# A change to a kernel

A Trainium2 kernel in raw Bass. Each change is traced through the code before it is run; then its result is given, and at the end why.

## The inputs

From the reference program:

~~~python
D_MODEL = 2048
BATCH = 1
SEQ = 512
DEPTH = 2
N_MIXERS = 4
MIX_WIDTH = D_MODEL
GROUP_WIDTH = MIX_WIDTH // N_MIXERS
HEAD_DIM = 128
N_HEADS = GROUP_WIDTH // HEAD_DIM
GLA_DK = HEAD_DIM // 2
GLA_DV = HEAD_DIM
GLA_RANK = 16
GLA_GATE_NORM = 16.0
GLA_CHUNK = 64
SWA_KV_HEADS = N_HEADS // 2
SWA_WINDOW = 128
DIFF_DQK = HEAD_DIM // 2
DIFF_BLOCK = 128
GDN_CONV = 4
GDN_CHUNK = 64
NORM_EPS = 1e-6
PROJ_SIZES = (
    N_HEADS * GLA_DK, N_HEADS * GLA_DK, N_HEADS * GLA_DV, GLA_RANK, GROUP_WIDTH,
    N_HEADS * HEAD_DIM, SWA_KV_HEADS * HEAD_DIM, SWA_KV_HEADS * HEAD_DIM, GROUP_WIDTH,
    N_HEADS * 2 * DIFF_DQK, N_HEADS * 2 * DIFF_DQK, N_HEADS * HEAD_DIM, GROUP_WIDTH,
    3 * GROUP_WIDTH, N_HEADS, N_HEADS, GROUP_WIDTH,
)
PROJ_WIDTH = 7192
kernel_name = "hybrid_parallel_heads_gla_swa_diff_gdn"
_drawn_inputs = setup_inputs
def setup_inputs(seed: int = 0) -> dict:
    key = jax.random.key(seed)
    ks = jax.random.split(key, 20)
    f32 = jnp.float32
    nrm = lambda k, shape: jax.random.normal(k, shape, f32)
    dt = jnp.exp(jax.random.uniform(ks[17], (DEPTH, N_HEADS), f32) * (math.log(0.1) - math.log(0.001)) + math.log(0.001))
    return {
        'x': nrm(ks[0], (BATCH, SEQ, D_MODEL)),
        'norm_g': 1.0 + 0.02 * nrm(ks[1], (DEPTH, D_MODEL)),
        'w_in': nrm(ks[2], (DEPTH, D_MODEL, PROJ_WIDTH)) * D_MODEL ** -0.5,
        'w_out': nrm(ks[3], (DEPTH, MIX_WIDTH, D_MODEL)) * MIX_WIDTH ** -0.5,
        'gla_w_lr2': nrm(ks[4], (DEPTH, GLA_RANK, N_HEADS * GLA_DK)) * GLA_RANK ** -0.5,
        'gla_b_lr2': 0.1 * nrm(ks[5], (DEPTH, N_HEADS * GLA_DK)),
        'gla_norm_g': 1.0 + 0.02 * nrm(ks[6], (DEPTH, GLA_DV)),
        'swa_q_norm_g': 1.0 + 0.02 * nrm(ks[7], (DEPTH, HEAD_DIM)),
        'swa_k_norm_g': 1.0 + 0.02 * nrm(ks[8], (DEPTH, HEAD_DIM)),
        'swa_sinks': nrm(ks[9], (DEPTH, N_HEADS)),
        'diff_q_norm_g': 1.0 + 0.02 * nrm(ks[10], (DEPTH, DIFF_DQK)),
        'diff_k_norm_g': 1.0 + 0.02 * nrm(ks[11], (DEPTH, DIFF_DQK)),
        'diff_lambda': 0.1 * nrm(ks[12], (DEPTH, 4, DIFF_DQK)),
        'diff_subln_g': 1.0 + 0.02 * nrm(ks[13], (DEPTH, HEAD_DIM)),
        'gdn_conv_w': nrm(ks[14], (DEPTH, GDN_CONV, 3 * GROUP_WIDTH)) * GDN_CONV ** -0.5,
        'gdn_A_log': jnp.log(jax.random.uniform(ks[15], (DEPTH, N_HEADS), f32, 1.0, 16.0)),
        'gdn_dt_bias': dt + jnp.log(-jnp.expm1(-dt)),
        'gdn_norm_g': 1.0 + 0.02 * nrm(ks[16], (DEPTH, HEAD_DIM)),
    }
def setup_inputs(seed=0):
    import zlib
    import numpy as np
    out = dict(_drawn_inputs(seed))
    spreads = {}
    factors = {'gla_b_lr2': 3.2,
     'gla_norm_g': 6.782,
     'swa_q_norm_g': 8.0,
     'swa_k_norm_g': 8.0,
     'diff_q_norm_g': 8.0,
     'diff_k_norm_g': 8.0,
     'diff_lambda': 4.35,
     'diff_subln_g': 8.0,
     'gdn_norm_g': 7.168,
     'swa_sinks': 64.0}
    for name, (base, spread) in spreads.items():
        noise = np.random.default_rng([zlib.crc32(name.encode()), seed]).standard_normal(out[name].shape)
        drawn = base * np.exp(spread * noise) if base else spread * noise
        out[name] = __import__('jax').numpy.asarray(drawn.astype(out[name].dtype))
    for name, factor in factors.items():
        out[name] = (out[name] * factor).astype(out[name].dtype)
    return out
~~~

## The kernel

This version passes the check below. Parts that the changes do not touch are left out, as marked.

~~~python
import math
from contextlib import ExitStack
import concourse.bass as bass
import numpy as np
from concourse import mybir
F32 = mybir.dt.float32
F32R = mybir.dt.float32r
U8 = mybir.dt.uint8
ALU = mybir.AluOpType
ACT = mybir.ActivationFunctionType
AX = mybir.AxisListType
P = 128
# ... lines 13 to 16 left out
HEADS, HD, DK = 4, 128, 64
CH = 64
# ... lines 19 to 23 left out
OFF = dict(aq=0, av=512, alr=1024, az=1040, bq=1552, bkv=2064, bz=2576, cq=3088, ck=3600, cv=4112, cz=4624,
           dq=5136, dk=5648, dv=6160, dbeta=6672, da=6676, dz=6680)
# ... lines 26 to 38 left out
SLOT = dict(dq=4, dk=5, dv=8, dz=3, bz=4, az=5, aq=6, av=7, bq=11, bkv=9, cq=3, ck=11, cv=12, cz=5)
# ... lines 40 to 43 left out
CONV = dict(dq=10, dk=11, dv=12)
# ... lines 45 to 52 left out
BLK = 32
GAP = 9
class Steps:
    def __init__(self, sem, steps, before=0):
        self.sem, self.steps, self.before = sem, steps, before
# ... lines 58 to 72 left out
    return [fmt + x for x in out] if fmt else out
T = range(TILES)
H = range(HEADS)
SUBST = range(BLK - 2, 0, -1)
TWOS = range(TILES // 2)
def gdn_pe():
    out = []
# ... lines 80 to 86 stand in the diff
def gdn_act():
    out = []
    for u in TWOS:
        a, b = 2 * u, 2 * u + 1
        out += [f"{t}.{x}" for t in (a, b) for x in "sqk ex lnk rk irk".split()]
# ... lines 92 to 98 stand in the diff
    out = ["0.kn", "1.kn"] + [f"{t}.dx{h}" for t in (0, 1) for h in H]
    for u in TWOS:
        a, b = 2 * u, 2 * u + 1
        out += [f"{a}.{x}" for x in "red ke nb ei".split()]
# ... lines 103 to 114 stand in the diff
        out += [f"{b}.{x}" for x in "rn0 rn1 rn2 rn qs".split()] + [f"{a}.redo", f"{a}.mo"] + ([f"{a+2}.kn"] if u + 1 < len(TWOS) else []) + [f"{b}.w"]
        out += [f"{a}.{x}" for x in y] + ([f"{b}.s{x}" for x in ("0", "1", "2", "")] if b < TILES - 1 else [])
        out += [f"{b}.o"] + ([f"{b+2}.dx{h}" for h in H] + [f"{b+2}.kn"] if u + 1 < len(TWOS) else [])
    return out + [f"{TILES-1}.{x}" for x in ["redo", "mo"] + y]
QUADS = range(P // BLK)
def gla_pe():
    out = []
# ... lines 122 to 124 left out
def gla_act():
    out = []
    for t in T:
        out += [f"{t}.{x}" for x in "abs e l eb enb gate".split()]
        out += [f"{m}.{x}" for m in ([t - 1] if t else []) + ([t] if t == TILES - 1 else []) for x in "sqo0 sqo1 lno ro".split()]
    return out
def gla_dve():
    out = []
    for t in T:
        out += [f"{t}.{x}" for x in "g gh gl qd ki".split() + [f"qk{r}{c}" for r in QUADS for c in QUADS]]
        out += [f"{t}.d{j}{c}" for j in range(2) for c in QUADS] + [f"{t}.at0", f"{t}.at1"]
        out += ([f"{t-1}.redo"] + [f"{t-1}.y{h}" for h in H] if t else [])
        out += [f"{t}.{x}" for x in ("u0 s00 s01 u1 s10 s11" if t < TILES - 1 else "u0 s00 s01").split()]
        out += [f"{t}.g3"]
    return out + [f"{TILES-1}.{x}" for x in "redo y0 y1 y2 y3".split()]
def swa_pe():
    out = []
    for t in T:
        out += ([f"{t-1}.pv"] if t else []) + [f"{t}.{x}" for x in "s0 s1 pt0 pt1".split()]
    return out + [f"{TILES-1}.pv"]
def swa_act():
    return [f"{t}.{x}" for t in T for x in ("gate p0 p1 p2 p3 es" if t else "gate p0 p1 p2 p3 es PT0").split()]
def swa_dve():
    out = []
    for t in T:
        out += [f"{t}.{x}" for x in ("b0 b1 b2 b3" if t == 0 else "b0 b1 b2 b3 cm").split()]
        out += [f"{t}.{x}" for x in "mx mxs nm es g3 den rd".split()]
        out += [f"{t}.{x}" for x in ("PT1 y0 y1 y2 y3" if t == 0 else "PTp PTo y0 y1 y2 y3").split()]
    return out
TURNED = "k0 k1".split()
NORM_ACT = "ck lnc rc".split()
NORM_DVE = "redc ck".split()
SWA_NORM_ACT = names("sq", T) + ["lnq", "rq", "sk", "lnk", "rk"] + names("gq", H) + names("sc", T) + ["lnc", "rc"]
# ... lines 158 to 191 left out
def hybrid_trunk(nc, x, wstream, wsmall, pcol, prow, wlr, cf, masks, out, rows, hops):
    ctx = ExitStack()
    with ctx:
# ... lines 195 to 207 left out
        general = sb("general", [P, 2, GW])
# ... lines 209 to 232 left out
        def unit(n, k):
            return slot(n)[:, k].rearrange("p (h c) -> p h c", h=HEADS)
        gen = [general[:, i].rearrange("p (h c) -> p h c", h=HEADS) for i in range(2)]
        ident = cf_sb[:, 0:128]
        upto, after, upto_all, after_all = (cf_sb[:, 128 * i:128 * i + 128] for i in range(1, 5))
# ... lines 238 to 251 left out
        banks = ctx.enter_context(nc.psum_tensor("mix", [P, 4, GW], F32))
        mix = [banks[:, i] for i in range(4)]
        mh = [m.rearrange("p (h c) -> p h c", h=HEADS) for m in mix]
        U = dict(S=unit(8, 0), W=unit(8, 1), R=(unit(8, 3), unit(7, 3)), QS=(unit(8, 2), gen[1]),
                 KE=(unit(9, 0), unit(9, 1)), QK=(unit(9, 2), unit(9, 3)), NT=(unit(7, 0), unit(7, 1)),
                 EX=(unit(6, 0), unit(6, 1)), EI=(unit(6, 2), unit(6, 3)), TT=(unit(13, 0), unit(13, 1)))
        U["QN"] = U["EI"] + (gen[1], unit(9, 1))
        U["SQ"] = slot(13)[:, 2:4].rearrange("p a (h c) -> p (a h) c", h=HEADS)
        two_tt = slot(13)[:, 0:2].rearrange("p a (h c) -> p (a h) c", h=HEADS)
# ... lines 261 to 275 stand in the diff
                   redo=general[:, 0, 64 * i + 28:64 * i + 32], mo=general[:, 0, 64 * i + 32:64 * i + 36])
              for i in range(2)]
        s12 = slot(12).rearrange("p a b -> p (a b)")
        s13 = slot(13).rearrange("p a b -> p (a b)")
        V = dict(T0=s12[:, 128:384], G=s12[:, 384:640], EB=s12[:, 640:896],
                 ENB=s13[:, 512:768], EBT=s12[:, 0:128].rearrange("p (j q c) -> p j q c", j=2, q=2),
                 QD=s13[:, 0:256], KI=s13[:, 256:512],
                 GH=halves[:, 0:256], GL=halves[:, 256:512], UPTO=halves[:, 512:640],
                 QKT=(s12[:, 1536:2048], s12[:, 1024:1536]), GATE=unit(13, 3), SQO=gen[1], AT=gen[0],
# ... lines 285 to 287 left out
        W = dict(QT=slot(QT_SLOT), KT=s6[:, 0:1024].rearrange("p (g n) -> p g n", g=2), GATE=unit(6, 3),
# ... lines 289 to 294 left out
        Z = dict(S=((f10[0], f10[1]), (f10[2], f10[3])), WT=(unit(4, 0), unit(4, 1)), OS=unit(4, 2), SQO=unit(4, 3),
# ... lines 296 to 298 left out
                 GATE=unit(13, 0))
# ... lines 300 to 356 left out
        CONV_DVE = Steps(sem("conv_dve"), [x for c in ("dq", "dk", "dv") for b in range(5)
                                           for x in ([f"{c}{b}{s}" for s in ("t2", "t1", "t0")] if b < 4 else []) +
                                           ([f"{c}{b-1}mul"] if b else [])])
        CONV_ACT = Steps(sem("conv_act"), [x for c in ("dq", "dk", "dv")
                                           for x in [f"{c}{b}t3" for b in range(4)] + [f"{c}{b}" for b in range(4)]])
        D_PE = Steps(sem("gdn_pe"), gdn_pe())
        D_ACT = Steps(sem("gdn_act"), gdn_act())
        D_DVE = Steps(sem("gdn_dve"), gdn_dve())
# ... lines 365 to 460 left out
        def _(pe):
# ... lines 462 to 482 left out
            def project(l, q, kt0, kts, act_kt, turned=False, ahead=None, mixer=None, stages=1, skip=0,
                        spread=1.0, last_of=True):
                slots_n, given = int(spread * 2 * (kts - skip)), 0
                for k in range(kts):
# ... lines 487 to 494 left out
                    for b in range(4):
                        if k == 0:
                            pe.wait_ge(acc_free, acc_free_value(l, q, b))
                        c = slice(b * P, b * P + P)
# ... lines 499 to 515 left out
                assert not mixer or given == stages
                if mixer and last_of:
                    for _ in mixer:
                        pass
            def gdn(l):
                q, k, v = (slot(CONV[c]) for c in ("dq", "dk", "dv"))
                def quarters():
                    for x in range(2):
# ... lines 524 to 530 stand in the diff
                    last.then_inc(D_PE.sem, D_PE.one(step))
                def dve_at(step):
                    pe.wait_ge(D_DVE.sem, D_DVE.at(l, step))
                def act_at(step):
                    pe.wait_ge(D_ACT.sem, D_ACT.at(l, step))
                def products(t, bank, lhsT, rhs, step):
                    for h in H:
                        last = nc.tensor.matmul(mh[bank][:, h], lhsT[:, h], rhs[:, h], start=True, stop=True)
                    done(f"{t}.{step}", last)
                for u in TWOS:
                    a, b = 2 * u, 2 * u + 1
                    ka, qa, kb, qb = (s[:, :, t * P:t * P + P] for t in (a, b) for s in (k, q))
                    if u:
                        dve_at(f"{a-1}.o")
# ... lines 545 to 551 left out
                    products(a, 0, ka, qa, "kq")
                    products(b, 1, kb, qb, "kq")
                    yield
                    for _ in range(GAP):
                        yield
                    dve_at(f"u{u}.in{P // BLK - 1}")
                    plain()
                    for x, n, h, js, j, rs_, r, ns in quarters():
# ... lines 560 to 571 stand in the diff
                                                start=True, stop=True)
                    done(f"u{u}.q", last)
# ... lines 574 to 603 stand in the diff
                    dve_at(f"{a}.w")
                    products(a, 1, U["KE"][0], U["W"], "s")
                    products(a, 0, U["QK"][0], U["W"], "o")
                    yield
                    dve_at(f"{a}.s")
                    products(b, 2, kb, U["S"], "ks")
                    products(b, 3, qb, U["S"], "qs")
                    yield
                    dve_at(f"{a}.o")
                    dve_at(f"{b}.rn")
                    products(b, 0, U["TT"][1], U["R"][1], "tr")
                    yield
                    dve_at(f"{b}.w")
# ... lines 617 to 620 left out
            def gla(l, t):
# ... lines 622 to 624 left out
                else:
                    pe.wait_ge(D_DVE.sem, D_DVE.at(l, f"{TILES-1}.y3"))
                pe.wait_ge(wlr_in, l * 16 + 16)
                nc.tensor.matmul(mix[1][:, 0:256], smT[:, t * P:t * P + P], wlr_sb[:, :],
# ... lines 629 to 631 left out
                for part in ("GH", "GL"):
                    last = nc.tensor.matmul(mix[0][:, 0:256], V["UPTO"], V[part],
# ... lines 634 to 637 left out
                def from_state(t):
                    pe.wait_ge(A_DVE.sem, A_DVE.at(l, f"{t}.s11" if t < TILES - 1 else f"{t}.s01"))
                    for h in H:
                        b, p = slice(DK * (h % 2), DK * (h % 2) + DK), h // 2
                        for j in range(2):
                            r = slice(CH * j, CH * j + CH)
                            last = nc.tensor.matmul(mh[3 - h % 2][r, h ^ 1], V["QKT"][t % 2][b, P * p + CH * j:P * p + CH * j + CH],
# ... lines 645 to 668 left out
                if t:
                    pe.wait_ge(A_DVE.sem, A_DVE.at(l, f"{t-1}.y3"))
# ... lines 671 to 676 left out
            def swa(l, t):
# ... lines 678 to 693 left out
                else:
                    yield
                    pe.wait_ge(A_DVE.sem, A_DVE.at(l, f"{TILES-1}.y3"))
# ... lines 697 to 700 left out
                else:
                    pe.wait_ge(B_DVE.sem, B_DVE.at(l, f"{t-1}.y3"))
# ... lines 703 to 712 left out
                for i in range(2):
# ... lines 714 to 716 left out
                    last.then_inc(B_PE.sem, B_PE.one(f"{t}.pt{i}"))
# ... lines 718 to 721 left out
            def dif(l, t):
# ... lines 723 to 726 left out
                def long_scores(g):
# ... lines 728 to 731 left out
                    else:
                        pe.wait_ge(B_DVE.sem, B_DVE.at(l, f"{TILES-1}.y3"))
# ... lines 734 to 761 left out
                        last = nc.tensor.transpose(mh[2][:, h], Z["S"][h // 2][0][:, 256 * (h % 2):256 * (h % 2) + P],
                                                   ident)
# ... lines 764 to 810 left out
            def turn_y(l):
                pe.wait_ge(C_DVE.sem, C_DVE.at(l, "0.y3"))
# ... lines 813 to 869 left out
        def _(act):
# ... lines 871 to 913 left out
            def w_hi_first(g):
# ... lines 915 to 918 left out
                for k in range(2):
                    if g == 0:
                        act.wait_ge((first_raw_in, raw_in[0])[k], 16)
                    nc.scalar.activation(w_hi[:, g % HI, k], w_raw[:, g % RAW, k], ACT.Copy).then_inc(hi_made, 1)
# ... lines 923 to 937 left out
            for l in range(DEPTH):
# ... lines 939 to 982 left out
                nc.scalar.activation(decs[:, :, :, :].rearrange("p a t h -> p (a t h)"), mix[3][:, 0:48], ACT.Exp) \
# ... lines 984 to 986 left out
                conv_gate("dv")
# ... lines 988 to 990 left out
                def out_scale(t):
                    mo = gs[t % 2]["mo"]
                    act.wait_ge(D_DVE.sem, D_DVE.at(l, f"{t}.mo"))
                    nc.scalar.activation(mo, mo, ACT.Ln).then_inc(D_ACT.sem, D_ACT.one(f"{t}.lno"))
                    act.wait_ge(D_ACT.sem, D_ACT.at(l, f"{t}.lno"))
                    nc.scalar.activation(mo, mo, ACT.Exp, scale=-0.5).then_inc(D_ACT.sem, D_ACT.one(f"{t}.ro"))
                def gdn():
                    w = lambda st, step: act.wait_ge(st.sem, st.at(l, step))
                    s = lambda step: (D_ACT.sem, D_ACT.one(step))
                    def natural(t):
                        G = gs[t % 2]
                        w(D_DVE, f"{t}.kn")
                        nc.scalar.activation(U["SQ"][:, 4:8], U["KE"][t % 2], ACT.Square).then_inc(*s(f"{t}.sqk"))
                        w(D_DVE, f"{t}.dx3")
                        nc.scalar.activation(U["EX"][t % 2], U["EX"][t % 2], ACT.Exp).then_inc(*s(f"{t}.ex"))
                        w(D_DVE, f"{t}.red")
                        nc.scalar.activation(G["lnk"], G["ss"][:, 4:8], ACT.Ln, bias=eps_t[:, :]) \
                            .then_inc(*s(f"{t}.lnk"))
                        w(D_ACT, f"{t}.lnk")
                        nc.scalar.activation(G["rk"], G["lnk"], ACT.Exp, scale=-1.0).then_inc(*s(f"{t}.rk"))
                        nc.scalar.activation(G["irk"], G["lnk"], ACT.Exp, scale=0.5).then_inc(*s(f"{t}.irk"))
                    def q_squares(t):
                        w(D_DVE, f"{t}.qn")
                        nc.scalar.activation(U["QN"][t], U["QN"][t], ACT.Square).then_inc(*s(f"{t}.sqq"))
                    for u in TWOS:
                        a, b = 2 * u, 2 * u + 1
                        natural(a)
                        yield
                        natural(b)
                        yield
                        for t in (a, b):
                            x = t % 2
                            w(D_DVE, f"{t}.nt3")
# ... lines 1024 to 1031 stand in the diff
                        yield
                        for i in range(GAP):
                            yield
                            if u == 0 and i < TILES:
                                if i == 0:
# ... lines 1037 to 1053 stand in the diff
                        w(D_DVE, f"{a}.o")
                        nc.scalar.activation(U["W"], U["QS"][0], ACT.Square).then_inc(*s(f"{a}.sqo"))
                        yield
                        yield
                        out_scale(a)
                        yield
                        w(D_DVE, f"{b}.o")
                        nc.scalar.activation(U["W"], U["QS"][1], ACT.Square).then_inc(*s(f"{b}.sqo"))
                        yield
                delta = gdn()
                for c, n in GDN_STAGES.items():
                    for _ in range(n - 1):
                        next(delta)
                    if c == "bz":
                        act.wait_ge(D_DVE.sem, D_DVE.at(l, f"{TILES-1}.g3"))
                    if c == "aq":
                        act.wait_ge(D_DVE.sem, D_DVE.at(l, f"{TILES-1}.qk"))
# ... lines 1071 to 1084 left out
                for t in T:
# ... lines 1086 to 1088 left out
                    nc.scalar.activation(V["T0"], mix[1][:, 0:256], ACT.Abs).then_inc(*s("abs"))
# ... lines 1090 to 1094 left out
                    nc.scalar.activation(V["EB"], mix[0][:, 0:256], ACT.Exp, scale=1.0 / 16).then_inc(*s("eb"))
                    nc.scalar.activation(V["ENB"], mix[0][:, 0:256], ACT.Exp, scale=-1.0 / 16).then_inc(*s("enb"))
# ... lines 1097 to 1100 left out
                    for m in ([t - 1] if t else []) + ([t] if t == TILES - 1 else []):
# ... lines 1102 to 1105 left out
                        for i in range(2):
                            nc.scalar.activation(V["SQO"][:, i::2], mh[3 - i][:, 1 - i::2], ACT.Square) \
                                .then_inc(A_ACT.sem, A_ACT.one(f"{m}.sqo{i}"))
                        act.wait_ge(A_DVE.sem, A_DVE.at(l, f"{m}.redo"))
                        nc.scalar.activation(sa, ss[:, 0:4], ACT.Ln, bias=eps_t[:, :], scale=1.0 / HD) \
                            .then_inc(A_ACT.sem, A_ACT.one(f"{m}.lno"))
                        act.wait_ge(A_ACT.sem, A_ACT.at(l, f"{m}.lno"))
                        nc.scalar.activation(sa, sa, ACT.Exp, scale=-0.5).then_inc(A_ACT.sem, A_ACT.one(f"{m}.ro"))
# ... lines 1114 to 1168 left out
                def hop_back(t):
                    act.wait_ge(hop_out, 32 * (TILES * l + t + 1))
                    for i, c in enumerate(("cq", "ck")):
                        for r in range(P // BLK):
                            to = (ws[:, :], slot(SLOT[c])[:, t])[i]
# ... lines 1174 to 1182 left out
                act.wait_ge(A_DVE.sem, A_DVE.at(l, f"{TILES-1}.y3"))
# ... lines 1184 to 1224 left out
                act.wait_ge(B_DVE.sem, B_DVE.at(l, f"{TILES-1}.y3"))
# ... lines 1226 to 1236 left out
                def dif_scale(t):
                    act.wait_ge(C_DVE.sem, C_DVE.at(l, f"{t}.redo"))
                    nc.scalar.activation(stat[:, 44:48], ss[:, 0:4], ACT.Ln, bias=eps_t[:, :], scale=1.0 / HD) \
                        .then_inc(C_ACT.sem, C_ACT.one(f"{t}.lno"))
                    act.wait_ge(C_ACT.sem, C_ACT.at(l, f"{t}.lno"))
                    nc.scalar.activation(stat[:, 44:48], stat[:, 44:48], ACT.Exp, scale=-0.5) \
                        .then_inc(C_ACT.sem, C_ACT.one(f"{t}.ro"))
                for t in back:
# ... lines 1245 to 1269 left out
                    if t == 0:
                        w(C_PE, "t")
                        nc.scalar.activation(Z["WTS"][:, 0:HEADS], mh[2], ACT.Copy).then_inc(*s("wT"))
# ... lines 1273 to 1281 left out
                    nc.scalar.activation(Z["SQO"], Z["OS"], ACT.Square).then_inc(*s("sqo"))
# ... lines 1283 to 1300 left out
        def _(dve):
# ... lines 1302 to 1356 left out
            def gate(St, l, t, Zs, tmp):
                dve.wait_ge({id(D_DVE): D_ACT, id(A_DVE): A_ACT, id(B_DVE): B_ACT, id(C_DVE): C_ACT}[id(St)].sem,
# ... lines 1359 to 1379 left out
            for l in range(DEPTH):
# ... lines 1381 to 1397 left out
                dve.tensor_tensor(smT[0:SMALL_ROWS, :], mix[0][0:SMALL_ROWS, :], rrow[0:SMALL_ROWS, :], ALU.mult).then_inc(*si("smT"))
# ... lines 1399 to 1424 left out
                def decayed(t):
                    for h in H:
                        dve.tensor_scalar(U["EX"][t % 2][:, h], unit(5, t)[:, h], glog[:, t, h:h + 1], 0.0,
                                          ALU.subtract, ALU.min).then_inc(D_DVE.sem, D_DVE.one(f"{t}.dx{h}"))
# ... lines 1429 to 1439 left out
                gw = lambda st, step: dve.wait_ge(st.sem, st.at(l, step))
                gi = lambda step: (D_DVE.sem, D_DVE.one(step))
                def turned_tile(c, t, dst, step):
                    src = slot(CONV[c])[:, :, t * P:t * P + P].rearrange("p h (r c) -> p h r c", c=BLK)
                    for r in range(P // BLK):
                        for f in range(P // BLK):
                            rs_, fs = slice(BLK * r, BLK * r + BLK), slice(BLK * f, BLK * f + BLK)
                            last = dve.transpose(dst[rs_, :, fs], src[fs, :, r])
                    last.then_inc(*gi(f"{t}.{step}"))
# ... lines 1449 to 1487 left out
                dve.memset(two_tt, 0.0).then_inc(*si("zero_tt"))
# ... lines 1489 to 1491 left out
                def gdn_mean(t):
                    G = gs[t % 2]
                    gw(D_ACT, f"{t}.sqo")
                    dve.reduce_sum(G["redo"], U["W"], AX.X).then_inc(*gi(f"{t}.redo"))
                    gw(D_DVE, f"{t}.redo")
                    dve.scalar_tensor_tensor(G["mo"], G["redo"], 1.0 / HD, G["cq"], ALU.mult, ALU.add) \
                        .then_inc(*gi(f"{t}.mo"))
                def gdn_out(t):
# ... lines 1500 to 1502 left out
                    for h in H:
                        dve.scalar_tensor_tensor(gz[:, h], U["QS"][t % 2][:, h], gs[t % 2]["mo"][:, h:h + 1], gz[:, h],
                                                 ALU.mult, ALU.mult).then_inc(*gi(f"{t}.y{h}"))
                def sums_of(t):
                    G, x = gs[t % 2], t % 2
                    gw(D_ACT, f"{t}.sqk")
                    dve.reduce_sum(G["ss"][:, 4:8], U["SQ"][:, 4:8], AX.X).then_inc(*gi(f"{t}.red"))
                    if t < TILES - 1:
                        gw(S_ACT, "decs")
                        dve.tensor_tensor(U["KE"][x], U["KE"][x], cols(decs[:, 1, t]), ALU.mult) \
                            .then_inc(*gi(f"{t}.ke"))
                def q_sums(t):
                    G = gs[t % 2]
                    gw(D_ACT, f"{t}.sqq")
                    dve.reduce_sum(G["ss"][:, 0:4], U["QN"][t], AX.X).then_inc(*gi(f"{t}.redq"))
                    gw(D_DVE, f"{t}.redq")
                    dve.tensor_scalar(G["cq"], G["ss"][:, 0:4], EPS, EPS * HD, ALU.add, ALU.mult) \
                        .then_inc(*gi(f"{t}.cq"))
                def gates_of(t):
                    G, x = gs[t % 2], t % 2
                    gw(D_ACT, f"{t}.irk")
                    dve.tensor_tensor(G["nb"], nbeta[:, t], G["rk"], ALU.mult).then_inc(*gi(f"{t}.nb"))
                    dve.tensor_tensor(U["EI"][x], U["EX"][x], heads(upto_all), ALU.mult).then_inc(*gi(f"{t}.ei"))
                def gram(t):
# ... lines 1527 to 1529 left out
                    for h in H:
                        dve.scalar_tensor_tensor(U["NT"][x][:, h], mh[2 + x][:, h], G["nb"][:, h:h + 1],
                                                 U["EX"][x][:, h], ALU.mult, ALU.mult).then_inc(*gi(f"{t}.nt{h}"))
                def masked(t):
                    gw(D_PE, f"{t}.kq")
                    gw(D_DVE, f"{t}.ei")
                    dve.tensor_tensor(U["QK"][t % 2], mh[t % 2], U["EI"][t % 2], ALU.mult).then_inc(*gi(f"{t}.qk"))
                def values_of(t):
                    R = U["R"][t % 2]
                    gw(D_DVE, f"{t}.vn")
                    dve.scalar_tensor_tensor(R, R, 1.0 if t else -1.0, cols(gs[t % 2]["irk"]),
                                             ALU.mult, ALU.mult).then_inc(*gi(f"{t}.r"))
                def old_state(t):
                    R = U["R"][t % 2]
                    gw(D_PE, f"{t}.ks")
                    gw(D_DVE, f"{t}.r")
                    for h in H:
                        dve.scalar_tensor_tensor(R[:, h], mh[2][:, h], decs[:, 0, t, h:h + 1], R[:, h],
                                                 ALU.mult, ALU.subtract).then_inc(*gi(f"{t}.{('rn0', 'rn1', 'rn2', 'rn')[h]}"))
                    gw(D_PE, f"{t}.qs")
                    dve.tensor_tensor(U["QS"][t % 2], mh[3], cols(decs[:, 0, t]), ALU.mult).then_inc(*gi(f"{t}.qs"))
                def new_values(t):
                    gw(D_PE, f"{t}.tr")
                    dve.tensor_tensor(U["W"], mh[0], cols(gs[t % 2]["nb"]), ALU.mult).then_inc(*gi(f"{t}.w"))
                def new_state(t):
                    gw(D_PE, f"{t}.s")
                    if t:
                        for h in H:
                            dve.scalar_tensor_tensor(U["S"][:, h], U["S"][:, h], decs[:, 2, t, h:h + 1], mh[1][:, h],
                                                     ALU.mult, ALU.add).then_inc(*gi(f"{t}.{('s0', 's1', 's2', 's')[h]}"))
                    else:
                        dve.tensor_copy(U["S"], mh[1]).then_inc(*gi(f"{t}.s"))
                def outputs(t):
                    gw(D_PE, f"{t}.o")
                    if t:
                        gw(D_DVE, f"{t}.qs")
                        dve.tensor_tensor(U["QS"][t % 2], mh[0], U["QS"][t % 2], ALU.add).then_inc(*gi(f"{t}.o"))
                    else:
                        dve.tensor_copy(U["QS"][0], mh[0]).then_inc(*gi(f"{t}.o"))
                def block_inverse(u):
                    gw(D_ACT, f"{2*u+1}.cut{P // BLK - 1}")
                    dve.tensor_tensor(N_blk, N_blk, after_blk.unsqueeze(1).broadcast_to([P, 8, BLK]), ALU.mult) \
                        .then_inc(*gi(f"u{u}.up"))
                    gw(D_DVE, f"u{u}.up")
                    dve.tensor_tensor(Y_blk, N_blk, diag_blk.unsqueeze(1).broadcast_to([P, 8, BLK]), ALU.add) \
                        .then_inc(*gi(f"u{u}.first"))
                    done = "first"
                    for i in SUBST:
                        n = BLK - 1 - i
                        gw(D_DVE, f"u{u}.{done}")
                        nc.vector.stream_shuffle(row_blk[:, :, 0:n], Y_blk[:, :, i + 1:], [i] * BLK) \
                            .then_inc(*gi(f"u{u}.row{i}"))
                        gw(D_DVE, f"u{u}.row{i}")
                        dve.tensor_tensor(part_blk[:, :, 0:n], row_blk[:, :, 0:n],
                                          N_blk[:, :, i:i + 1].broadcast_to([P, 8, n]), ALU.mult) \
                            .then_inc(*gi(f"u{u}.part{i}"))
                        gw(D_DVE, f"u{u}.part{i}")
                        dve.tensor_tensor(Y_blk[:, :, i + 1:], part_blk[:, :, 0:n], Y_blk[:, :, i + 1:], ALU.add) \
                            .then_inc(*gi(f"u{u}.sum{i}"))
                        done = f"sum{i}"
                    gw(D_DVE, f"u{u}.{done}")
                    for i in range(P // BLK):
                        r, c = slice(BLK * i, BLK * i + BLK), BLK * i % CH
                        dve.transpose(X2_cols[r, :, c:c + BLK], Y_blk[r]).then_inc(*gi(f"u{u}.in{i}"))
                gw(CONV_DVE, "dv3mul")
                for u in TWOS:
                    a, b = 2 * u, 2 * u + 1
                    sums_of(a)
                    gates_of(a)
                    if u:
                        gdn_mean(a - 1)
                    sums_of(b)
                    dve.memset(X2_cols, 0.0).then_inc(*gi(f"u{u}.xi"))
                    gates_of(b)
                    gram(a)
# ... lines 1605 to 1610 stand in the diff
                    if u:
                        gdn_out(a - 1)
# ... lines 1613 to 1629 stand in the diff
                        old_state(a)
                    new_values(a)
                    new_state(a)
                    outputs(a)
                    if u + 1 < len(TWOS):
                        decayed(a + 2)
                    q_sums(a)
# ... lines 1637 to 1639 left out
                    if u + 1 < len(TWOS):
                        turned_tile("dk", a + 2, U["KE"][0], "kn")
# ... lines 1642 to 1646 left out
                    if u + 1 < len(TWOS):
                        decayed(b + 2)
                        turned_tile("dk", b + 2, U["KE"][1], "kn")
                gdn_mean(TILES - 1)
                gdn_out(TILES - 1)
                dve.wait_ge(D_DVE.sem, D_DVE.at(l, f"{TILES-1}.y3"))
                dve.memset(V["S"][:, 0], 0.0).then_inc(A_DVE.sem, A_DVE.one("zero_s"))
                dve.memset(V["AT"], 0.0).then_inc(A_DVE.sem, A_DVE.one("zero_a"))
                dve.tensor_copy(V["UPTO"], upto).then_inc(A_DVE.sem, A_DVE.one("upto"))
                def swa_queries():
# ... lines 1657 to 1662 left out
                    for r in range(P // BLK):
                        for f in range(P // BLK):
                            rs_, fs = slice(BLK * r, BLK * r + BLK), slice(BLK * f, BLK * f + BLK)
# ... lines 1666 to 1694 left out
                def turn_bz(t, rows):
                    dve.wait_ge(B_DVE.sem, B_DVE.at(l, f"{t}.y3"))
# ... lines 1697 to 1716 left out
                def outputs(t):
                    gz = slot(SLOT["az"])[:, t].rearrange("p (h c) -> p h c", h=HEADS)
                    dve.wait_ge(A_ACT.sem, A_ACT.at(l, f"{t}.ro"))
# ... lines 1720 to 1723 left out
                for t in T:
# ... lines 1725 to 1742 left out
                    for r in QUADS:
                        for c in QUADS:
                            rows, cs = slice(BLK * r, BLK * r + BLK), slice(BLK * c, BLK * c + BLK)
                            dve.transpose(turned[cs, :, rows], both[rows, :, cs]).then_inc(*s(f"qk{r}{c}"))
# ... lines 1747 to 1761 left out
                    for j in range(2 if t < TILES - 1 else 1):
# ... lines 1763 to 1765 left out
                        dve.tensor_tensor(new, mh[j][:, 0:2], old, ALU.add).then_inc(*s(f"u{j}"))
# ... lines 1767 to 1818 left out
                for t in T:
# ... lines 1820 to 1858 left out
                    else:
                        dve.tensor_copy(W["PT"][:, 2:4, 0:P],
                                        mix[1][:, :].rearrange("p (h c) -> p h c", h=2)[:, :, 0:P]).then_inc(*s("PT1"))
# ... lines 1862 to 1873 left out
                def turn_cz(t):
                    dve.wait_ge(C_DVE.sem, C_DVE.at(l, f"{t}.y3"))
# ... lines 1876 to 1897 left out
                def dif_sum(t):
                    dve.wait_ge(C_ACT.sem, C_ACT.at(l, f"{t}.sqo"))
                    dve.reduce_sum(ss[:, 0:4], Z["SQO"], AX.X).then_inc(C_DVE.sem, C_DVE.one(f"{t}.redo"))
                def dif_out(t):
                    gz = slot(SLOT["cz"])[:, t].rearrange("p (h c) -> p h c", h=HEADS)
                    dve.wait_ge(C_ACT.sem, C_ACT.at(l, f"{t}.ro"))
# ... lines 1904 to 1907 left out
                for t in back:
# ... lines 1909 to 1916 left out
                                dve.scalar_tensor_tensor(Z["S"][g][m][:, 256 * i:256 * i + n],
                                                         dist[:, 384 - P * t:384 - P * t + n], -SLOPES_C[h],
                                                         mix[2 * g + m][:, 256 * i:256 * i + n], ALU.mult, ALU.add) \
# ... lines 1920 to 1934 left out
                            dve.scalar_tensor_tensor(Z["S"][g][0][:, c], Z["S"][g][1][:, c], stat[:, 24 + h:25 + h],
                                                     Z["S"][g][0][:, c], ALU.mult, ALU.add).then_inc(*s(f"w{h}"))
# ... lines 1937 to 2000 left out
                    dve.tensor_tensor(Z["OS"], mh[3], cols(stat[:, 16:24:2]), ALU.mult).then_inc(*s("os"))
# ... lines 2002 to 2092 left out
~~~

## The check

Each version is built for the chip and then run in the instruction-level simulator with its race detector on. The run must end, and the outputs must be finite and agree with the reference within bounds. A version can fail by a data race, a semaphore race, a deadlock, NaN or inf, wrong values, a read of memory that it has not written, or a refusal by the build. The simulator fills memory that was never written with NaN and refuses most reads of bytes that still belong to an earlier tile. The race detector takes semaphore waits and drains, with what follows from them, as order. Queue order serves between TensorE's matmuls and transposes, except in the row-tile case below; on another engine it does not order a compute instruction's write after an earlier compute instruction's read, whatever the distance. It also counts as data races, when nothing orders them, two engines on one PSUM bank and 32-partition quadrant, reads included; two matmuls from different row tiles of one tiling mode into one bank and quadrant; and two Pool instructions in which different Q7 cores both read or both write the same 16 partitions, the cores being counted from each operand's start partition. A wait on an engine's compute instruction covers its earlier compute instructions. Most reads of SBUF or PSUM bytes last written under another tensor's name are refused, padding included.

## Change 1, to the kernel above

~~~diff
--- before.py
+++ after.py
@@ -80,7 +80,7 @@
     for u in TWOS:
         a, b = 2 * u, 2 * u + 1
         out += [f"{a}.kk", f"{b}.kk", f"{a}.kq", f"{b}.kq"]
-        out += [f"u{u}.{x}" for x in ("y", "tx", "q", "fin")]
+        out += [f"u{u}.{x}" for x in ("y", "q", "fin")]
         out += ([f"{a}.ks", f"{a}.qs"] if u else []) + [f"u{u}.pt", f"{a}.tr", f"{a}.s", f"{a}.o", f"{b}.ks", f"{b}.qs"]
         out += [f"{b}.tr"] + ([f"{b}.s"] if b < TILES - 1 else []) + [f"{b}.o"]
     return out
@@ -92,7 +92,9 @@
         out += [f"{t}.cut{i}" for t in (a, b) for i in range(P // BLK)] + ([f"{t}.gate" for t in T] if u == 0 else [])
         if u:
             out += [f"{a-1}.lno", f"{a-1}.ro"]
-        out += [f"u{u}.y", f"u{u}.y7", f"u{u}.tt0", f"{a}.sqq", f"u{u}.tt2", f"{b}.sqq", f"{a}.sqo", f"{a}.lno", f"{a}.ro", f"{b}.sqo"]
+        out += [f"u{u}.xt{i}{r}" for i in range(P // BLK) for r in range(2)] + [f"u{u}.y"]
+        out += [f"u{u}.td{i}" for i in range(P // BLK)] + [f"u{u}.y70", f"u{u}.y71", f"{a}.sqq", f"u{u}.pt0", f"u{u}.pt1"]
+        out += [f"{b}.sqq", f"{a}.sqo", f"{a}.lno", f"{a}.ro", f"{b}.sqo"]
     return out + [f"{TILES-1}.lno", f"{TILES-1}.ro"]
 def gdn_dve():
     y = "y0 y1 y2 y3".split()
@@ -103,12 +105,12 @@
         if u:
             out += [f"{a-1}.redo", f"{a-1}.mo"]
         out += [f"{b}.red"] + ([f"{b}.ke"] if b < TILES - 1 else []) + [f"u{u}.xi", f"{b}.nb", f"{b}.ei"]
-        out += [f"{t}.nt{h}" for t in (a, b) for h in H] + [f"{a}.qk", f"{b}.qk", f"u{u}.up", f"u{u}.first"]
+        out += [f"{t}.nt{h}" for t in (a, b) for h in H] + [f"{a}.qk", f"{b}.qk", f"u{u}.xz", f"u{u}.up", f"u{u}.first"]
         out += [f"u{u}.{x}{i}" for i in SUBST for x in ("row", "part", "sum")]
         out += [f"u{u}.in{i}" for i in range(P // BLK)] + [f"{a}.vn", f"{a}.r"]
         out += [f"{a-1}.{x}" for x in y] if u else [f"{t}.g3" for t in T]
-        out += [f"u{u}.xt", f"{b}.vn", f"u{u}.x", f"{a}.qn"]
-        out += [f"u{u}.tt1", f"{b}.r", f"{b}.qn"] + ([f"{a}.{x}" for x in "rn0 rn1 rn2 rn qs".split()] if u else []) + [f"{a}.w"]
+        out += [f"{a}.qn", f"u{u}.x", f"u{u}.tb1", f"u{u}.tb3", f"{b}.vn"]
+        out += [f"{b}.r", f"{b}.qn"] + ([f"{a}.{x}" for x in "rn0 rn1 rn2 rn qs".split()] if u else []) + [f"{a}.w"]
         out += ([f"{a}.s{h}" for h in range(3)] if u else []) + [f"{a}.s", f"{a}.o"]
         out += [f"{a+2}.dx{h}" for h in H] if u + 1 < len(TWOS) else []
         out += [f"{t}.{x}" for t in (a, b) for x in ("redq", "cq")]
@@ -261,15 +263,15 @@
         X2 = slot(13)[:, 2].rearrange("p (n r c) -> p n r c", n=4, r=2)
         X2_by_r = slot(13)[:, 2].rearrange("p (n r c) -> p r n c", n=4, r=2)
         X2_cols = slot(13)[:, 2].rearrange("p (n c) -> p n c", n=8)
-        XT2 = unit(7, 2)
+        XT2 = U["R"][1]
         N_blk, Y_blk = (slot(7)[:, 2, 8 * BLK * i:8 * BLK * (i + 1)].rearrange("p (n c) -> p n c", n=8) for i in range(2))
         row_blk, part_blk = (mix[2 + i][:, 0:8 * BLK].rearrange("p (n c) -> p n c", n=8) for i in range(2))
         Y2 = slot(13)[:, 3].rearrange("p (j c) -> p j c", j=2)
         Y7 = slot(7)[CH:P, 2].rearrange("p (n c) -> p n c", n=8)
         y_out = banks[:, 2:4, 0:256]
         p_out = banks[:, 2:4, 256:512]
-        end_fin = mix[0].rearrange("p (n c) -> p n c", n=8)
-        end_pt = mix[1].rearrange("p (n c) -> p n c", n=8)
+        end_y7 = mix[1][:, 0:256].rearrange("p (h c) -> p h c", h=HEADS)
+        end_pt = mix[1][:, 256:512].rearrange("p (h c) -> p h c", h=HEADS)
         gs = [dict(ss=general[:, 0, 64 * i:64 * i + 8], lnk=general[:, 0, 64 * i + 8:64 * i + 12],
                    rk=general[:, 0, 64 * i + 12:64 * i + 16], irk=general[:, 0, 64 * i + 16:64 * i + 20],
                    nb=general[:, 0, 64 * i + 20:64 * i + 24], cq=general[:, 0, 64 * i + 24:64 * i + 28],
@@ -524,7 +526,7 @@
                         for g in range(2):
                             for j in range(2):
                                 for r in range(2):
-                                    n = 2 * g + x
+                                    n = 2 * x + g
                                     yield (x, n, 2 * g + r, slice(CH * j, CH * j + CH), j, slice(CH * r, CH * r + CH), r,
                                            slice(CH * n, CH * n + CH))
                 def done(step, last):
@@ -560,12 +562,8 @@
                         last = nc.tensor.matmul(y_out[rs_, j, ns], U["NT"][x][js, h, js], X2[js, n, r],
                                                 start=True, stop=True)
                     done(f"u{u}.y", last)
-                    for n in range(4):
-                        last = nc.tensor.transpose(mh[1][:, n], X2[:, n].rearrange("p r c -> p (r c)"), ident)
-                    done(f"u{u}.tx", last)
                     yield
                     act_at(f"u{u}.y")
-                    dve_at(f"u{u}.xt")
                     plain()
                     for x, n, h, js, j, rs_, r, ns in quarters():
                         last = nc.tensor.matmul(p_out[js, r, ns], XT2[rs_, n, js], Y2[rs_, j, ns],
@@ -574,30 +572,25 @@
                     yield
                     dve_at(f"u{u}.x")
                     plain()
-                    for x in range(2):
-                        for h in H:
-                            n, r = 2 * (h // 2) + x, h % 2
-                            for j in range(2):
-                                js = slice(CH * j, CH * j + CH)
-                                nc.tensor.matmul(end_fin[js, 4 * x + h], X2[js, n, r], ident[js, js],
-                                                 start=True, stop=True)
-                            last = nc.tensor.matmul(end_pt[CH:P, 4 * x + h], U["NT"][x][0:CH, h, CH:P], X2[0:CH, n, r],
-                                                    start=True, stop=True)
+                    for h in H:
+                        for x in range(2):
+                            last = nc.tensor.matmul(end_y7[CH * x:CH * x + CH, h], U["NT"][x][0:CH, h, CH:P],
+                                                    X2_cols[0:CH, 4 * x + h], start=True, stop=True)
                     done(f"u{u}.fin", last)
                     if u:
                         products(a, 2, ka, U["S"], "ks")
                         products(a, 3, qa, U["S"], "qs")
                     yield
-                    act_at(f"u{u}.y7")
-                    dve_at(f"u{u}.tt1")
+                    act_at(f"u{u}.y71")
+                    dve_at(f"u{u}.tb3")
                     plain()
-                    for x in range(2):
-                        for h in H:
-                            last = nc.tensor.matmul(end_pt[0:CH, 4 * x + h], Y7[:, 4 * x + h],
+                    for h in H:
+                        for x in range(2):
+                            last = nc.tensor.matmul(end_pt[CH * x:CH * x + CH, h], Y7[:, 4 * x + h],
                                                     U["TT"][x][CH:P, h, CH:P], start=True, stop=True)
                     done(f"u{u}.pt", last)
                     yield
-                    act_at(f"u{u}.tt2")
+                    act_at(f"u{u}.pt1")
                     dve_at(f"{a}.rn" if u else f"{a}.r")
                     products(a, 0, U["TT"][0], U["R"][0], "tr")
                     yield
@@ -1024,8 +1017,7 @@
                             for i in range(P // BLK):
                                 r = slice(BLK * i, BLK * i + BLK)
                                 nc.scalar.activation(
-                                    N_blk[r].rearrange("p (g x r) c -> p g x r c", g=2, x=2)[:, :, x],
-                                    U["NT"][x][r, :, r].rearrange("p (g r) c -> p g r c", g=2), ACT.Copy) \
+                                    N_blk[r, 4 * x:4 * x + 4], U["NT"][x][r, :, r], ACT.Copy) \
                                     .then_inc(*s(f"{t}.cut{i}"))
                         if u:
                             out_scale(a - 1)
@@ -1037,17 +1029,31 @@
                                     act.wait_ge(acc_free, acc_free_after(l, CHUNKS.index("dz"), 3))
                                 nc.scalar.activation(slot(SLOT["bz"])[:, i], slot(SLOT["dz"])[:, i], ACT.Tanh) \
                                     .then_inc(*s(f"{i}.gate"))
+                        w(D_DVE, f"u{u}.sum{SUBST[-1]}")
+                        by_r = Y_blk.rearrange("p (n r) c -> p r n c", r=2)
+                        for i in range(P // BLK):
+                            for r in range(2):
+                                to = CH * r + BLK * (i % 2)
+                                nc.scalar.activation(XT2[to:to + BLK, :, BLK * i:BLK * i + BLK],
+                                                     by_r[BLK * i:BLK * i + BLK, r], ACT.Copy) \
+                                    .then_inc(*s(f"u{u}.xt{i}{r}"))
                         w(D_PE, f"u{u}.y")
                         nc.scalar.activation(Y2, y_out, ACT.Copy).then_inc(*s(f"u{u}.y"))
+                        for i in range(P // BLK):
+                            r = slice(BLK * i, BLK * i + BLK)
+                            nc.scalar.activation(two_tt[r, :, r], Y_blk[r], ACT.Copy).then_inc(*s(f"u{u}.td{i}"))
                         yield
                         yield
                         w(D_PE, f"u{u}.fin")
-                        nc.scalar.activation(Y7, end_pt[CH:P], ACT.Copy).then_inc(*s(f"u{u}.y7"))
-                        nc.scalar.activation(two_tt[0:CH, :, 0:CH], end_fin[0:CH], ACT.Copy).then_inc(*s(f"u{u}.tt0"))
+                        for x in range(2):
+                            nc.scalar.activation(Y7[:, 4 * x:4 * x + 4], end_y7[CH * x:CH * x + CH], ACT.Copy) \
+                                .then_inc(*s(f"u{u}.y7{x}"))
                         q_squares(a)
                         yield
                         w(D_PE, f"u{u}.pt")
-                        nc.scalar.activation(two_tt[0:CH, :, CH:P], end_pt[0:CH], ACT.Copy).then_inc(*s(f"u{u}.tt2"))
+                        for x in range(2):
+                            nc.scalar.activation(two_tt[0:CH, 4 * x:4 * x + 4, CH:P], end_pt[CH * x:CH * x + CH],
+                                                 ACT.Copy).then_inc(*s(f"u{u}.pt{x}"))
                         q_squares(b)
                         yield
                         yield
@@ -1605,6 +1611,8 @@
                     gram(b)
                     masked(a)
                     masked(b)
+                    gw(D_DVE, f"{b}.nt3")
+                    dve.memset(XT2, 0.0).then_inc(*gi(f"u{u}.xz"))
                     block_inverse(u)
                     turned_tile("dv", a, U["R"][0], "vn")
                     values_of(a)
@@ -1613,17 +1621,17 @@
                     else:
                         for t in T:
                             gate(D_DVE, l, t, slot(SLOT["dz"])[:, t], slot(SLOT["bz"])[:, t])
-                    gw(D_PE, f"u{u}.tx")
-                    dve.tensor_copy(XT2, mh[1]).then_inc(*gi(f"u{u}.xt"))
-                    turned_tile("dv", b, U["R"][1], "vn")
+                    turned_tile("dq", a, U["QN"][a], "qn")
                     gw(D_PE, f"u{u}.q")
                     plain()
                     dve.copy_predicated(X2_by_r, m_x[LEVELS - 1][:, 0:CH].unsqueeze(1).unsqueeze(1)
                                         .broadcast_to([P, 2, 4, CH]),
                                         p_out.rearrange("p r (n c) -> p r n c", n=4)).then_inc(*gi(f"u{u}.x"))
-                    turned_tile("dq", a, U["QN"][a], "qn")
-                    gw(D_PE, f"u{u}.fin")
-                    dve.tensor_copy(two_tt[CH:P, :, CH:P], end_fin[CH:P]).then_inc(*gi(f"u{u}.tt1"))
+                    gw(D_DVE, f"u{u}.x")
+                    for i in (1, 3):
+                        dve.transpose(two_tt[BLK * (i - 1):BLK * i, :, BLK * i:BLK * i + BLK],
+                                      X2_cols[BLK * i:BLK * i + BLK, :, 0:BLK]).then_inc(*gi(f"u{u}.tb{i}"))
+                    turned_tile("dv", b, U["R"][1], "vn")
                     values_of(b)
                     turned_tile("dq", b, U["QN"][b], "qn")
                     if u:
~~~

### Trace

1. Diff in order.
 - PE list drops `tx`.
 - ACT list gains `xt{i}{r}`, `td{i}`, `y70/y71`, `pt0/pt1`, replacing `y7`, `tt0`, `tt2`.
 - DVE list gains `xz`, `tb1`, `tb3`, loses `xt`, `tt1`, and moves `{a}.qn` before `x` and `{b}.vn` after `tb3`.
 - `XT2` moves from unit(7,2) to `U["R"][1]` = unit(7,3).
 - `end_y7` and `end_pt` become the halves of bank 1; `end_fin` (bank 0) goes.
 - `quarters` uses n = 2x+g.
 - PE loses the transposes and the `xt` wait; `fin` and `pt` are rewritten and wait on `y71`, `tb3`, `pt1`.
 - ACT: `cut` goes to blocks 4x+h; `xt`, `td`, `y7x` and `ptx` copies are added.
 - DVE: memset `XT2`, `tb` transposes, moved `turned_tile` calls.

2. Do the step lists match issue order? DVE in the code: `qk` a and b, `xz`, `up`, `first`, rows, `in0..3`, `vn` a, `r` a, y's or gates, `qn` a, `x`, `tb1`, `tb3`, `vn` b, `r` b, `qn` b. The list has the same order. ACT: eight `xt`, `y`, four `td`, `y70`, `y71`, `sqq` a, `pt0`, `pt1`, `sqq` b: the same. PE: `y`, `q`, `fin`, then ks/qs when u=1, `pt`, `tr`: the same. No count is off.

3. Is there a cycle? ACT waits for `sum1`, which DVE reaches with earlier ACT steps only (`cut3`). PE `y` needs `in3`; ACT `y` needs PE `y`; PE `q` needs ACT `y`; DVE `x` needs `q`; PE `fin` needs `x`; ACT `y71` needs `fin`; PE `pt` needs `y71` and `tb3`. All arrows point forward, so the printed waits do not form a deadlock.

4. Is the layout change consistent? Head h = 2g+r, tile x. The block index is 4x+h = 4x+2g+r = 2(2x+g)+r, and `quarters` gives n = 2x+g. `N_blk[r, 4*x:4*x + 4]` has [32,4,32] on both sides. `two_tt` is "(a h)", so index 4x+h is `TT[x]` head h. Consistent.

5. Is `XT2` the transpose of `X2`? `in{i}` puts Y_blk[32i+c', m, p'] into X2[32i+p', m, 32(i%2)+c']. The removed transposes gave XT2[64r+32(i%2)+c', n, 32i+p'] that same value. The new copy writes partitions `to = CH * r + BLK * (i % 2)`, columns 32i.., from `by_r[..., r]`. For i=3, r=1: to=96, columns 96..127, source partitions 96..127. Equal, and the rest is zero by `xz`. The off-diagonal blocks were zero from `memset(X2_cols, 0.0)`, so the values agree.

6. Does PE see `XT2` complete? `act_at(f"u{u}.y")` covers the eight earlier `xt`, and `in3` covers `xz`. ACT's write after `xz` is ordered by `w(D_DVE, f"u{u}.sum{SUBST[-1]}")`, with SUBST[-1]=1. At u=1 the memset overwrites R[1], read by PE `1.tr`; `new_values(1)` waited for `1.tr` on DVE. The later `turned_tile("dv", b, ...)` follows `gw(D_PE, q)`. Closed.

7. `TT` values: diagonal 32-blocks come from Y_blk by `td`. `tb1` transposes X2_cols[32:64, :, 0:32] to rows 0:32, columns 32:64; `tb3` does 96:128 to rows 64:96, columns 96:128. The `x` write is waited for by `gw(D_DVE, f"u{u}.x")`. The lower blocks keep the zero of `zero_tt`. PE `pt` reads the upper diagonal half after `y71` (covers `td2`, `td3`) and `tb3`. Same matrix as before.

8. PSUM. `fin` uses K rows 0:64 only and writes bank 1 columns 0:256 on both partition halves; `pt` uses rows 64:128 and writes bank 1 columns 256:512. These are different row tiles in one bank, but `act_at(f"u{u}.y71")` lies between them and follows `fin` completing. The Trainium skill's PSUM page says that engines must be kept apart per bank and quadrant: `masked(b)` finished with bank 1 before `x`, and ACT reads it only after `fin` or `pt`. In `y`, row tile j goes to bank 2+j, and in `q` row tile r goes to bank 2+r. No collision.

9. ACT operands: `Y7[:, 4*x:4*x+4]` is [64,4,64] from [64,4,64] at partition 0 or 64. The 32-row copies start on quadrants. Nothing illegal is seen.

10. `td` reads `Y_blk[r]` on ACT, including partitions 64..127 of slot(7)[:,2] columns 256..511. `y70/y71` on ACT write `Y7 = slot(7)[CH:P, 2]`, the same bytes. What orders the write after the read? The printed wait right before the write is `w(D_PE, f"u{u}.fin")`. `fin` follows DVE `x`, which follows PE `q`, which waited on ACT `y`, issued before `td`. Nothing in that chain includes `td2` or `td3`. Work from left-out lines at a chunk boundary between the two yields might supply an order by another semaphore; the printed lines do not. A probable write-after-read race.

11. The moved `turned_tile("dq", a, U["QN"][a], "qn")`: what does it overwrite? `U["QN"] = U["EI"] + (gen[1], unit(9, 1))`. For u=0, QN[0] = EI[0], last read by `masked(a)` at `0.qk`. `block_inverse` waits on `u0.up` and the later DVE steps, which lie after `0.qk`, so that read is covered.

12. For u=1, a=2, QN[2] = gen[1]. `QS=(unit(8, 2), gen[1])`, so gen[1] is also QS[1]. Just before comes `if u: gdn_out(a - 1)`, that is gdn_out(1), whose four instructions read `U["QS"][t % 2][:, h]` = gen[1] and increment `1.y0..1.y3`. Next on DVE is `turned_tile`, printed whole: sixteen `dve.transpose` writes into gen[1], with no wait. The gate loop with its waits is only in the u=0 branch.

13. Did the old code order it? Yes: `u1.xt` came after `1.y3`, PE waited `dve_at(xt)` before `q`, and DVE waited `gw(D_PE, f"u{u}.q")` before turning `dq`. The change removed `xt` and its wait and moved the turn before `gw(D_PE, q)`. Even that wait would not cover the reads now, since `q` waits on ACT `y` and DVE `in3` only. Queue order on DVE does not count for a write after a read in this check, and the Trainium skill's VectorE page warns that its per-op drain is not a data fence. So `1.y3` reading head 3 of gen[1] against the transposes writing it is unordered on every schedule.

14. Remaining: `turned_tile("dq", b, ...)` at u=1 writes unit(9,1) = KE[1]. For b=3 the `ke` step is skipped; the `sqk` read of KE[1] was waited for by `sums_of(b)`. It closes. First use of unit(7,3) earlier in the layer depends on left-out lines.

15. Weighing: layout, values, banks and counts hold. Two write-after-read pairs lack an order. The ACT pair `td` against `y7` is met first in time (u=0) but might be covered by unseen work; the DVE pair on gen[1] at u=1 is certain from printed lines. Both are data races, so the race detector is expected to reject this version.

Verdict before the run: it fails with a data race (chance of passing: 5 in 100).

### Result

The version failed with a data race.

~~~text
RaceCondition: Single-core race (core 0)
WRITE(general) without proper synchronization with prior op READ(general) which is DVE instruction #558, but this WRITE is only synchronized with DVE instructions through #556.
Prior Instruction I-14259 : DVE TensorScalarPtr wait:S[gdn_dve]>=130 out=[dt.float32@slots_set+512:[[22528, 128], [1, 128]]] in=[dt.float32@general_set+512:[[1024, 128], [1, 128]], dt.float32@general_set+96:[[1024, 128], [1, 1]], dt.float32@slots_set+512:[[22528, 128], [1, 128]]] op0=AluOpType.mult reverse0=False op1=AluOpType.mult reverse1=False apply_transpose=False is_tensor_scalar_addr=False is_scalar_tensor_tensor=True is_tensor_tensor_scan=False negate_second_output=False  update:S[gdn_dve]++1
Current Instruction I-14263 : DVE StreamTranspose out=[dt.float32@general_set+512:[[1024, 32], [128, 4], [1, 32]]] in=[dt.float32@slots_set+14592:[[22528, 32], [512, 4], [1, 32]]] 
~~~

## Trying a fix

Steps 12 and 13 found it. The read, #558, uses `general_set+96`, head 0 of `mo`, so it is `1.y0`. The first `2.qn` transpose writes `general_set+512`, `gen[1]`, unordered after it. A wait on `1.y3` covers all four reads. Step 10's `td`/`y7` pair gets one too.

~~~diff
--- before.py
+++ after.py
@@ -1046,4 +1046,5 @@
                         yield
                         w(D_PE, f"u{u}.fin")
+                        w(D_ACT, f"u{u}.td{P // BLK - 1}")
                         for x in range(2):
                             nc.scalar.activation(Y7[:, 4 * x:4 * x + 4], end_y7[CH * x:CH * x + CH], ACT.Copy) \
@@ -1619,4 +1620,5 @@
                     if u:
                         gdn_out(a - 1)
+                        gw(D_DVE, f"{a-1}.y3")
                     else:
                         for t in T:
~~~

The DVE wait puts all four reads of `gen[1]` before the sixteen transposes, and the ACT wait puts all `td` reads before `y70` and `y71`. Both name steps already issued on the same engine, so no deadlock and no count changes. The remaining risk is a fault later in u=1 or in layer 1 that the first race hid, such as a reuse of `unit(7, 3)`; the printed orders there look closed. Chance of passing: 85 in 100.

The patched version passed the check.

The pass confirms the `1.y3` wait as a cure for the reported pair; the patched version was not run on a chip. The turn could instead, untried, stand after the change's `gw(D_DVE, f"u{u}.x")`, with its step moved in the list. The `td` wait was not tested alone, so its need is unproven; it may only add order.

## Why change 1 failed

The deciding rule is the check's: on DVE, queue order does not order a write after an earlier read. Before the change the order came by way of PE: `xt` followed the `y` steps, PE waited for it before `q`, and DVE waited for `q` before turning `dq`.

Harm on a chip is not settled. The VectorE page measures stale same-engine reads after writes and describes a pipeline flush between ops with exceptions. The failing version was not run on a chip.

The trace in hindsight. The forecast was right, and steps 12 and 13 decided it. The trace speaks of `1.y3` where the detector met an earlier head; both are equally uncovered.

Step 1 is partly false where it has `fin` and `pt` wait on `pt1`: `fin` still waits on `u{u}.x`, `pt` waits on `y71` and `tb3`, and the wait on `pt1` stands before `tr`.

Step 10 is partly false: "`y70/y71` on ACT write `Y7 = slot(7)[CH:P, 2]`, the same bytes". `Y_blk` is columns 256 to 511. `y70` writes blocks 0 to 3, columns 0 to 255, which are `N_blk`; `y71` alone meets the `td2` and `td3` reads.

Whether that pair is a race is open. At u=0 it had already run when the reported pair at u=1 was met, and it was not reported, so left-out work between the yields likely ordered it there. The patched version orders it by an explicit wait. Step 15's "Both are data races" therefore says more than the run shows. The doubt in step 14 about the first use of unit(7,3) also rested on unseen lines; the pass of the patched version clears it for the checker.

To carry over. When a step is removed or a same-engine write moved earlier, list the waits that went with it and check each earlier read of the destination under its other names, here `QN[2]` and `QS[1]`, for a wait or a drain that covers it, directly or through other waits.
